# A change to a kernel

A Trainium2 kernel in Tile for eight cores. Each change is traced through the code before it is run; then its result is given, and at the end why.

## The inputs

From the reference program:

~~~python
D_MODEL = 1024
BATCH = 1
SEQ = 2048
DEPTH = 1
CHUNK = 64
GMLP_BLOCK = 128
SB_QBLOCK = 128
MIX_WIDTH = D_MODEL
WIDTH_A = MIX_WIDTH // 2
WIDTH_B = MIX_WIDTH - WIDTH_A
HEAD_DIM = 64
HEADS_A = WIDTH_A // HEAD_DIM
HEADS_B = WIDTH_B // HEAD_DIM
IN_WIDTH = 3 * WIDTH_A + 4 * WIDTH_B
DEEPNORM_ALPHA = (2 * DEPTH) ** 0.25
DEEPNORM_BETA = (8 * DEPTH) ** -0.25
LN_EPS = 1e-5
kernel_name = "hybrid_gmlp_stickbreaking_deepnorm_adaln"
_first_inputs = setup_float32
_narrow_inputs = setup_float32
_drawn_inputs = setup_float32
def setup_float32(seed: int = 0) -> dict:
    key = jax.random.key(0)
    ks = jax.random.split(key, 12)
    f32 = jnp.float32
    x = jax.random.normal(ks[0], (BATCH, SEQ, D_MODEL), f32)
    c = jax.random.normal(ks[1], (BATCH, D_MODEL), f32)
    w_ada = jax.random.normal(ks[2], (DEPTH, D_MODEL, 3 * D_MODEL), f32) * (0.1 * D_MODEL ** -0.5)
    b_ada = jax.random.normal(ks[3], (DEPTH, 3 * D_MODEL), f32) * 0.02
    w_in = jax.random.normal(ks[4], (DEPTH, D_MODEL, IN_WIDTH), f32) * D_MODEL ** -0.5
    ln_v_g = 1.0 + 0.02 * jax.random.normal(ks[5], (DEPTH, WIDTH_A), f32)
    ln_v_b = 0.02 * jax.random.normal(ks[6], (DEPTH, WIDTH_A), f32)
    w_spatial = jax.random.normal(ks[7], (DEPTH, HEADS_A, GMLP_BLOCK, GMLP_BLOCK), f32) * GMLP_BLOCK ** -0.5
    b_spatial = 1.0 + 0.02 * jax.random.normal(ks[8], (DEPTH, HEADS_A, GMLP_BLOCK), f32)
    w_out = jax.random.normal(ks[9], (DEPTH, MIX_WIDTH, D_MODEL), f32) * (MIX_WIDTH ** -0.5 * DEEPNORM_BETA)
    ln_g = 1.0 + 0.02 * jax.random.normal(ks[10], (DEPTH, D_MODEL), f32)
    ln_b = 0.02 * jax.random.normal(ks[11], (DEPTH, D_MODEL), f32)
    return {"x": x, "c": c, "w_ada": w_ada, "b_ada": b_ada, "w_in": w_in,
            "ln_v_g": ln_v_g, "ln_v_b": ln_v_b, "w_spatial": w_spatial, "b_spatial": b_spatial,
            "w_out": w_out, "ln_g": ln_g, "ln_b": ln_b}
def setup_float32(seed=0):
    import zlib
    import numpy as np
    out = dict(_first_inputs(seed))
    spreads = {}
    factors = {'b_ada': 4.771,
     'ln_v_g': 8.0,
     'ln_v_b': 8.0,
     'b_spatial': 8.0,
     'ln_g': 2.923,
     'ln_b': 2.83}
    for name, (base, spread) in spreads.items():
        noise = np.random.default_rng([zlib.crc32(name.encode()), seed]).standard_normal(out[name].shape)
        drawn = base * np.exp(spread * noise) if base else spread * noise
        out[name] = __import__('jax').numpy.asarray(drawn.astype(out[name].dtype))
    for name, factor in factors.items():
        out[name] = (out[name] * factor).astype(out[name].dtype)
    return out
def setup_float32(seed=0):
    out = dict(_narrow_inputs(seed))
    wider = {'ln_v_g': 6.09, 'ln_v_b': 5.61, 'b_spatial': 5.46, 'ln_g': 3.28, 'ln_b': 3.29}
    for name, times in wider.items():
        mean = out[name].mean()
        out[name] = (mean + times * (out[name] - mean)).astype(out[name].dtype)
    return out
def setup_float32(seed=0):
    import zlib
    import numpy as np
    out = dict(_drawn_inputs(seed))
    spreads = {}
    factors = {}
    for name, (base, spread) in spreads.items():
        noise = np.random.default_rng([zlib.crc32(name.encode()), seed]).standard_normal(out[name].shape)
        drawn = base * np.exp(spread * noise) if base else spread * noise
        out[name] = __import__('jax').numpy.asarray(drawn.astype(out[name].dtype))
    for name, factor in factors.items():
        out[name] = (out[name] * factor).astype(out[name].dtype)
    return out
def setup_inputs():
    return {k: jnp.asarray(v).astype(jnp.bfloat16) for k, v in setup_float32(0).items()}
~~~

## The kernel

This version passes the check below.

~~~python
import concourse.bass as bass
import concourse.tile as tile
from concourse import mybir
from concourse.libnrt import PhysicalAddress
from concourse.replica_groups import get_dma_mask_from_physical, logical_to_physical_core_id
BF = mybir.dt.bfloat16
F32 = mybir.dt.float32
I32 = mybir.dt.int32
AF = mybir.ActivationFunctionType
OP = mybir.AluOpType
AX = mybir.AxisListType
ET = mybir.EngineType
GROUPS = [list(range(8))]
ALPHA = 2.0 ** 0.25
ALPHA_HI = 1.1875
EPS = 1e-5
def input_shard_spec():
    ax = ("core_a", "core_b", "hbm")
    return {
        "w_ada": (None, None, ax),
        "b_ada": (None, ax),
        "ln_v_g": (None, ax),
        "ln_v_b": (None, ax),
        "w_spatial": (None, ax, None, None),
        "b_spatial": (None, ax, None),
    }
def rsqrt(nc, pool, var, n, tag):
    ve = pool.tile([128, n], F32, name=f"ve_{tag}")
    nc.vector.tensor_scalar(ve[:], var, 0.0, EPS, OP.max, OP.add)
    sh = pool.tile([128, n], I32, name=f"sh_{tag}")
    nc.vector.tensor_scalar(sh[:], ve[:].bitcast(I32), 1, None, OP.arith_shift_right)
    y = pool.tile([128, n], F32, name=f"y_{tag}")
    nc.vector.tensor_scalar(y[:].bitcast(I32), sh[:], -1.0, float(0x5F3759DF), OP.mult, OP.add)
    t = pool.tile([128, n], F32, name=f"t_{tag}")
    for _ in range(2):
        nc.vector.tensor_tensor(t[:], y[:], y[:], OP.mult)
        nc.vector.tensor_tensor(t[:], t[:], ve[:], OP.mult)
        nc.vector.tensor_scalar(t[:], t[:], -0.5, 1.5, OP.mult, OP.add)
        nc.vector.tensor_tensor(y[:], y[:], t[:], OP.mult)
    return y
def to_rank0(tc, dst, src, sem_name):
    with tc.collective(replica_groups=GROUPS, shared_outs=[dst], sems=1, alternate_barrier_sems=True) as cc:
        for arm in tc.SwitchCoreId([ET.Pool]):
            me = arm.logical % 8
            phys = [logical_to_physical_core_id(arm.logical - me + r, arm.node_id_4) for r in range(8)]
            masks = [get_dma_mask_from_physical(p, phys[0]) for p in phys]
            pa = PhysicalAddress.from_phys(phys[0], node_id=arm.node_id_4)
            cc.remote_dma(dst[:, me, :], src, remote_sem=cc.sems[0], pid=pa.pnc, routing_id=pa.rid, dma_engine_mask=masks[me])
            if me == 0:
                cc.wait_inc(cc.sems[0], sum(m.bit_count() for m in masks), acquire=[dst])
def kernel(tc: tile.TileContext, ins: dict, outs: list) -> None:
    nc = tc.nc
    with (
        tc.sbuf_pool(name="const", bufs=1) as cp,
        tc.sbuf_pool(name="work", bufs=3) as wp,
        tc.psum_pool(name="ps", bufs=1) as pp,
        tc.manual_schedule(engines={ET.PE, ET.Activation, ET.DVE, ET.SP}),
    ):
        body(tc, nc, ins, outs, cp, wp, pp)
def body(tc, nc, ins, outs, cp, wp, pp):
    out = outs[0]
    mm = nc.tensor.matmul
    dve = nc.vector
    act = nc.scalar
    x = ins["x"][0]
    w_in = ins["w_in"][0]
    w_out = ins["w_out"][0]
    early = tc.sbuf_pool(name="early", bufs=1)
    ep = early.__enter__()
    crow = cp.tile([8, 128], BF, name="crow")
    bada = cp.tile([3, 128], BF, name="bada")
    wada = ep.tile([128, 8, 384], BF, name="wada")
    nc.sync.dma_start(out=crow[:], in_=ins["c"][0].rearrange("(k p) -> k p", p=128))
    nc.sync.dma_start(out=bada[:], in_=ins["b_ada"][0].rearrange("(j p) -> j p", p=128))
    nc.sync.dma_start(out=wada[:], in_=ins["w_ada"][0].rearrange("(k p) n -> p k n", p=128))
    wt = ep.tile([128, 8, 448], BF, name="wt")
    w_in_v = w_in.rearrange("(k p) n -> p k n", p=128)
    def load_w(i, sec):
        return nc.sync.dma_start(out=wt[:, :, i * 64 : (i + 1) * 64], in_=w_in_v[:, :, bass.ds(pid * 64 + sec * 512, 64)])
    xs = ep.tile([128, 16, 1024], BF, name="xs")
    def load_x(t):
        return nc.sync.dma_start(out=xs[:, t : t + 2, :], in_=x[t * 128 : (t + 2) * 128, :].rearrange("(t p) d -> p t d", p=128))
    load_x(0)
    pid = nc.partition_id()
    load_w(0, 3)
    load_w(1, 4)
    load_x(2)
    ident = cp.tile([128, 128], BF, name="ident")
    nc.gpsimd.memset(ident[:], 0.0)
    nc.gpsimd.affine_select(out=ident[:], in_=ident[:], pattern=[[-1, 128]], compare_op=OP.not_equal,
                            fill=1.0, base=0, channel_multiplier=1)
    ones = cp.tile([128, 128], BF, name="ones")
    dve.memset(ones[:], 1.0)
    kT = cp.tile([128, 2048], BF, name="kT")
    qT = cp.tile([128, 2048], BF, name="qT")
    dve.memset(kT[64:128, :], 0.0)
    dve.memset(qT[64:128, :], 0.0)
    vpad = cp.tile([128, 16, 128], BF, name="vpad")
    dve.memset(vpad[:, :, 0:64], 0.0)
    warm = cp.tile([1, 1], F32, name="warm")
    dve.memset(warm[:], 0.0)
    act.activation(warm[:], warm[:], AF.Softplus)
    ptc = pp.tile([128, 8], BF, name="ptc", tag="misc", bufs=1)
    nc.tensor.transpose(ptc[:], crow[:], ident[:8, :8])
    cT = cp.tile([128, 8], BF, name="cT")
    dve.tensor_copy(cT[:], ptc[:])
    pm = pp.tile([128, 3], F32, name="pm", tag="misc", bufs=1)
    for j in range(3):
        mm(pm[:, j : j + 1], bada[:], ident[:3, j : j + 1], start=True, stop=False)
        for k in range(8):
            mm(pm[:, j : j + 1], wada[:, k, j * 128 : (j + 1) * 128], cT[:, k : k + 1], start=False, stop=(k == 7))
    modr = cp.tile([128, 3], F32, name="modr")
    gate_inst = dve.tensor_copy(modr[:], pm[:])
    modall = cp.tile([128, 8, 3], F32, name="modall")
    with tc.collective(replica_groups=GROUPS, shared_outs=[modall[:]], sems=1) as cc:
        inc = cc.remote_dma_broadcast_einops(modall[:], modr[:], remote_sem=cc.sems[0], repeat="R p f -> S p R f")
        cc.wait_inc(cc.sems[0], inc, acquire=[modall[:]])
    modf = modall[:].rearrange("p r f -> p (r f)")
    late_loads = [load_x(4), load_x(6), load_w(4, 0), load_w(5, 1), load_w(6, 5)]
    late_loads += [load_x(8), load_x(10), load_x(12), load_x(14), load_w(2, 2), load_w(3, 6)]
    for ld in late_loads:
        tc.add_manual_dep(ld.ins, gate_inst.ins.name, mybir.DependencyInfo(mybir.DependencyClass.Sync, mybir.DependencyReason.DATA), reason="queue order")
    lnvg = cp.tile([128, 64], BF, name="lnvg")
    lnvb = cp.tile([128, 64], BF, name="lnvb")
    wsp = cp.tile([128, 128], BF, name="wsp")
    bsp = cp.tile([128, 1], BF, name="bsp")
    nc.sync.dma_start(out=lnvg[:], in_=ins["ln_v_g"][0].partition_broadcast(128))
    nc.sync.dma_start(out=lnvb[:], in_=ins["ln_v_b"][0].partition_broadcast(128))
    nc.sync.dma_start(out=wsp[:], in_=ins["w_spatial"][0, 0])
    nc.sync.dma_start(out=bsp[:], in_=ins["b_spatial"][0, 0].rearrange("(p o) -> p o", o=1))
    wo = cp.tile([128, 8, 1024], BF, name="wo")
    nc.sync.dma_start(out=wo[0:64], in_=w_out[0:512, :].rearrange("(h p) n -> p h n", p=64))
    nc.sync.dma_start(out=wo[64:128], in_=w_out[512:1024, :].rearrange("(h p) n -> p h n", p=64))
    xr = cp.tile([128, 2, 1024], BF, name="xr")
    for c in range(4):
        nc.sync.dma_start(out=xr[(c % 2) * 64 : (c % 2) * 64 + 64, c // 2, :], in_=x[bass.ds(pid * 64 + c * 512, 64), :])
    lng = cp.tile([128, 512], BF, name="lng")
    lnb = cp.tile([128, 512], BF, name="lnb")
    for nh in range(2):
        for dst, nm in ((lng, "ln_g"), (lnb, "ln_b")):
            nc.sync.dma_start(out=dst[nh * 64 : nh * 64 + 64, :], in_=ins[nm][0, nh * 512 : (nh + 1) * 512].partition_broadcast(64))
    cs = cp.tile([128, 16, 128], BF, name="cs")
    nc.gpsimd.memset(cs[:, :, 0:64], 0.0)
    nc.gpsimd.memset(cs[:, :, 64:128], 1.0)
    for b in (64, 96):
        v = cs[:, :, b : b + 32]
        nc.gpsimd.affine_select(out=v, in_=v, pattern=[[1, 16], [-1, 32]], compare_op=OP.is_gt, fill=0.0, base=0, channel_multiplier=0)
    for b in (64, 96):
        v = kT[b : b + 16, :].rearrange("p (t f) -> p t f", f=128)
        nc.gpsimd.affine_select(out=v, in_=v, pattern=[[-1, 16], [0, 128]], compare_op=OP.not_equal,
                                fill=-1.0, base=0, channel_multiplier=1)
    tri = cp.tile([128, 128], BF, name="tri")
    nc.gpsimd.memset(tri[:], -1.0)
    nc.gpsimd.affine_select(out=tri[:], in_=tri[:], pattern=[[-1, 128]], compare_op=OP.is_ge,
                            fill=0.0, base=0, channel_multiplier=1)
    neg = cp.tile([128, 128], BF, name="neg")
    nc.gpsimd.memset(neg[:], 0.0)
    nc.gpsimd.affine_select(out=neg[:], in_=neg[:], pattern=[[1, 128]], compare_op=OP.is_gt,
                            fill=-1.0e30, base=0, channel_multiplier=-1)
    onesc = cp.tile([128, 128], BF, name="onesc")
    nc.gpsimd.memset(onesc[:], 1.0 / 128.0)
    ida = []
    for i, val in enumerate((ALPHA_HI, ALPHA - ALPHA_HI)):
        a = cp.tile([128, 128], BF, name=f"ida{i}")
        nc.gpsimd.tensor_scalar(a[:], ident[:], val, None, OP.mult)
        ida.append(a)
    pair = cp.tile([128, 128], F32, name="pair")
    nc.gpsimd.memset(pair[:], 0.0)
    for base in (0, 64, -64):
        nc.gpsimd.affine_select(out=pair[:], in_=pair[:], pattern=[[-1, 128]], compare_op=OP.not_equal,
                                fill=0.5, base=base, channel_multiplier=1)
    xT = cp.tile([128, 8, 2048], BF, name="xT")
    def tr(t):
        px = pp.tile([128, 8, 128], BF, name="px", tag="px", bufs=2)
        for k in range(8):
            nc.tensor.transpose(px[:, k, :], xs[:, t, k * 128 : (k + 1) * 128], ident[:])
        dst = xT[:, :, t * 128 : (t + 1) * 128]
        if t % 2 == 0 or t >= 4:
            dve.tensor_copy(dst, px[:])
        else:
            act.copy(dst, px[:])
    for t in range(4):
        tr(t)
    shT = cp.tile([128, 8], BF, name="shT")
    sc1 = cp.tile([128, 8], F32, name="sc1")
    dve.tensor_scalar(sc1[:], modf[:, 8:16], 1.0, None, OP.add)
    dve.tensor_copy(shT[:], modf[:, 0:8])
    ws = cp.tile([128, 8, 448], BF, name="ws")
    def scale_w(lo, hi, eng):
        for k in range(8):
            eng.tensor_scalar(ws[:, k, lo:hi], wt[:, k, lo:hi], sc1[:, k : k + 1], None, OP.mult)
    scale_w(0, 128, dve)
    colb = cp.tile([128, 2], F32, name="colb")
    def col_bias(g, f):
        pb = pp.tile([128, 1], F32, name="pb", tag="pp", bufs=2)
        for k in range(8):
            mm(pb[:], wt[:, k, g * 128 : (g + 1) * 128], shT[:, k : k + 1], start=(k == 0), stop=(k == 7))
        dve.tensor_copy(colb[:, g : g + 1], pb[:])
    zs = cp.tile([128, 2048], BF, name="zs")
    ug = cp.tile([128, 16, 128], BF, name="ug")
    fill = []
    L = {}
    def add(cost, f):
        fill.append((cost, f))
    def unit_col(c, g):
        cols = slice(c * 512, (c + 1) * 512)
        p = [None]
        def step(k):
            def f():
                if k == 0:
                    p[0] = pp.tile([128, 512], F32, name="pcol", tag="pp", bufs=2)
                mm(p[0][:], ws[:, k, g * 128 : (g + 1) * 128], xT[:, k, cols], start=(k == 0), stop=(k == 7))
                if k == 7:
                    L["col", g, c] = True
                    if g == 0:
                        dve.tensor_scalar(qT[0:64, cols], p[0][0:64, :], colb[0:64, 0:1], 0.125, OP.add, OP.mult)
                        dve.tensor_scalar(kT[0:64, cols], p[0][64:128, :], colb[64:128, 0:1], None, OP.add)
                    else:
                        dve.tensor_scalar(zs[:, cols], p[0][:], colb[:, 1:2], 0.5, OP.add, OP.mult)
            return f
        for k in range(8):
            add(512, step(k))
    rowb = cp.tile([128, 192], BF, name="rowb")
    def unit_row(t):
        p = [None]
        def step(j, k):
            def f():
                if j == 0 and k == 0:
                    p[0] = pp.tile([128, 2, 192], F32, name="prow", tag="pp", bufs=2)
                mm(p[0][:, j, :], xT[:, k, (t + j) * 128 : (t + j + 1) * 128], ws[:, k, 256:448], start=(k == 0), stop=False)
                if k == 7:
                    mm(p[0][:, j, :], onesc[:], rowb[:], start=False, stop=True)
                    if j == 1:
                        dve.tensor_copy(ug[:, t : t + 2, :], p[0][:, :, 0:128])
                        dve.tensor_copy(vpad[:, t : t + 2, 64:128], p[0][:, :, 128:192])
            return f
        for j in range(2):
            for k in range(8):
                add(192, step(j, k))
    shB = ep.tile([128, 8, 128], BF, name="shB")
    def bias_rows():
        pbr = pp.tile([128, 192], F32, name="pbr", tag="pp", bufs=2)
        for k in range(8):
            mm(pbr[:], shB[:, k, :], wt[:, k, 256:448], start=(k == 0), stop=(k == 7))
        dve.tensor_copy(rowb[:], pbr[:])
    def bias_z():
        col_bias(1, None)
    lp = [None]
    def gate_diag():
        dg = L["dg"] = ep.tile([128, 8, 128], BF, name="dg")
        for j in range(8):
            dve.tensor_scalar(dg[:, j, :], ident[:], modf[:, 16 + j : 17 + j], None, OP.mult)
    gb = L["gb"] = cp.tile([128, 1024], BF, name="gb")
    def gate_rows(n):
        pg = pp.tile([128, 512], F32, name="pg", tag="pp", bufs=2)
        mm(pg[:], ones[:], L["dg"][:, n * 4 : n * 4 + 4, :], start=True, stop=True)
        dve.tensor_scalar(gb[:, n * 512 : (n + 1) * 512], pg[:], 1.0, None, OP.add)
    def late_loads2():
        early.__exit__(None, None, None)
        late = tc.sbuf_pool(name="late", bufs=1, reuse_waits="tile")
        lp[0] = late.__enter__()
        L["pool"] = late
        L["yall"] = []
        for i in range(2):
            ya = lp[0].tile([128, 8, 512], BF, name=f"yall{i}")
            nc.gpsimd.memset(ya[:], 0.0)
            L["yall"].append(ya)
        L.update(wog=wo, xr=xr, lng=lng, lnb=lnb)
    def scale_wo(i):
        h, s = i // 2, slice((i % 2) * 512, (i % 2) * 512 + 512)
        dve.tensor_tensor(wo[:, h, s], wo[:, h, s], L["gb"][:, s], OP.mult)
    mixT = cp.tile([128, 2048], BF, name="mixT")
    def gmlp_a():
        l = lp[0]
        act.activation(ug[:, :, 64:128], ug[:, :, 64:128], AF.Gelu_apprx_tanh)
        act.activation(ug[:, :, 0:64], ug[:, :, 0:64], AF.Gelu_apprx_tanh)
    def gmlp_stats():
        l = lp[0]
        va = ug[:, :, 64:128]
        st = l.tile([128, 2, 16], F32, name="st")
        sqf = l.tile([128, 16, 64], F32, name="sqf")
        dve.tensor_reduce(st[:, 0, :], va, AX.X, OP.add)
        dve.tensor_tensor(sqf[:], va, va, OP.mult)
        dve.tensor_reduce(st[:, 1, :], sqf[:], AX.X, OP.add)
        stall = l.tile([128, 8, 32], F32, name="stall")
        with tc.collective(replica_groups=GROUPS, shared_outs=[stall[:]], sems=1) as cc:
            inc = cc.remote_dma_broadcast_einops(stall[:], st[:].rearrange("p a b -> p (a b)"), remote_sem=cc.sems[0],
                                                 repeat="R p f -> S p R f")
            cc.wait_inc(cc.sems[0], inc, acquire=[stall[:]])
        nc.gpsimd.memset(wsp[0:64, 64:128], 0.0)
        bspf = l.tile([128, 1], F32, name="bspf")
        nc.gpsimd.tensor_copy(bspf[:], bsp[:])
        L["bspf"] = bspf
        L["wspT"] = l.tile([128, 128], BF, name="wspT")
        L["pgate"] = l.tile([128, 16, 64], BF, name="pgate")
        L["stall"] = stall
    def gmlp_b():
        l = lp[0]
        stall = L["stall"]
        va = ug[:, :, 64:128]
        tot = l.tile([128, 32], F32, name="tot")
        dve.tensor_reduce(tot[:], stall[:].rearrange("p r f -> p f r"), AX.X, OP.add)
        dve.tensor_scalar(tot[:], tot[:], 1.0 / 512.0, None, OP.mult)
        mu = tot[:, 0:16]
        var = l.tile([128, 16], F32, name="var")
        dve.tensor_tensor(var[:], mu, mu, OP.mult)
        dve.tensor_tensor(var[:], tot[:, 16:32], var[:], OP.subtract)
        rstd = rsqrt(nc, l, var[:], 16, "v")
        vh = l.tile([128, 16, 64], F32, name="vh")
        vhb = l.tile([128, 16, 64], BF, name="vhb")
        B3 = [128, 16, 64]
        dve.tensor_tensor(vh[:], va, mu.unsqueeze(2).to_broadcast(B3), OP.subtract)
        dve.tensor_tensor(vh[:], vh[:], rstd[:].unsqueeze(2).to_broadcast(B3), OP.mult)
        dve.tensor_tensor(vh[:], vh[:], lnvg[:].unsqueeze(1).to_broadcast(B3), OP.mult)
        dve.tensor_tensor(vhb[:], vh[:], lnvb[:].unsqueeze(1).to_broadcast(B3), OP.add)
        L["vhb"] = vhb
    def gmlp_w():
        pw = pp.tile([128, 128], BF, name="pw", tag="px", bufs=2)
        nc.tensor.transpose(pw[:], wsp[:], ident[:])
        dve.tensor_copy(L["wspT"][:], pw[:])
    def gmlp_mix(h):
        pg_ = L["pgate"]
        pmx = pp.tile([128, 8, 64], F32, name="pmx", tag="px", bufs=2)
        mm(pmx[:], L["wspT"][:], L["vhb"][:, h * 8 : (h + 1) * 8, :], start=True, stop=True)
        dve.scalar_tensor_tensor(pg_[:, h * 8 : (h + 1) * 8, :], pmx[:], L["bspf"][:], ug[:, h * 8 : (h + 1) * 8, 0:64],
                                 OP.add, OP.mult)
    def gmlp_t(h):
        pg_ = L["pgate"]
        pt = pp.tile([64, 8, 128], BF, name="pt", tag="px", bufs=2)
        for j in range(8):
            nc.tensor.transpose(pt[:, j, :], pg_[:, h * 8 + j, :], ident[:])
        cols = slice(h * 1024, (h + 1) * 1024)
        dve.tensor_tensor(mixT[0:64, cols], pt[:].rearrange("p a b -> p (a b)"), zs[0:64, cols], OP.mult)
    def silu(c):
        cols = slice(c * 512, (c + 1) * 512)
        th = wp.tile([128, 512], F32, name="th", bufs=2)
        act.activation(th[:], zs[:, cols], AF.Tanh)
        dve.scalar_tensor_tensor(zs[:, cols], th[:], 1.0, zs[:, cols], OP.add, OP.mult)
    col_bias(0, None)
    unit_col(0, 0)
    for _, f in fill:
        f()
    fill.clear()
    gate_diag()
    def weave(*units):
        lists = []
        for u in units:
            n = len(fill)
            u()
            lists.append(fill[n:])
            del fill[n:]
        items = [((i + 0.5) / len(l), j, e) for j, l in enumerate(lists) for i, e in enumerate(l)]
        fill.extend(e for *_, e in sorted(items, key=lambda z: z[:2]))
    def unit_tr(lo, hi):
        for t in range(lo, hi):
            add(1024, lambda t=t: tr(t))
    unit_tr(4, 8)
    add(0, lambda: dve.tensor_copy(shB[:], shT[:].unsqueeze(2).to_broadcast([128, 8, 128])))
    unit_col(1, 0)
    add(0, lambda: scale_w(256, 448, dve))
    unit_tr(8, 10)
    add(1536, bias_rows)
    weave(lambda: unit_tr(10, 12), lambda: [unit_row(t) for t in (0, 2)])
    unit_col(2, 0)
    add(512, lambda: gate_rows(0))
    weave(lambda: unit_tr(12, 16), lambda: [unit_row(t) for t in (4, 6)])
    unit_col(3, 0)
    add(512, lambda: gate_rows(1))
    add(0, lambda: scale_w(128, 256, dve))
    for t in range(8, 16, 2):
        unit_row(t)
    add(0, bias_z)
    add(0, late_loads2)
    add(0, gmlp_a)
    unit_col(3, 1)
    add(0, gmlp_stats)
    for c in (2, 0):
        unit_col(c, 1)
    add(0, gmlp_b)
    unit_col(1, 1)
    total = sum(c for c, _ in fill)
    sps = {}
    pcs = {}
    def colsum(c, t, first, last):
        off = max(0, t - 4 * c) * 128
        if first:
            pcs[c] = pp.tile([128, 512], F32, name="pc", tag=("pc", "misc")[c % 2], bufs=1)
        mm(pcs[c][:, off:], cs[:, t, :], sps[c, t][:], start=first, stop=last)
        if last:
            pc = pcs[c]
            cols = slice(c * 512, (c + 1) * 512)
            dve.tensor_copy(qT[64:96, cols], pc[64:96, :])
            hi = wp.tile([128, 512], BF, name="hi", bufs=2)
            dve.tensor_copy(hi[96:128, :], pc[96:128, :])
            dve.tensor_tensor(qT[96:128, cols], pc[96:128, :], hi[96:128, :], OP.subtract)
    def order(c):
        return [*range(4 * c, 4 * c + 4), *range(0, 4 * c)]
    blocks = [(c, t) for c in (0, 1, 3, 2) for t in order(c)]
    done = 0.0
    pend = []
    nwo = 0
    for i, (c, t) in enumerate(blocks):
        if t == 4 * c:
            slack = 1500
            while ("col", 0, c) not in L or slack > 0:
                slack -= 0 if ("col", 0, c) not in L else fill[0][0]
                cost, f = fill.pop(0)
                f()
                done += cost
        off = max(0, t - 4 * c) * 128
        pz = pp.tile([128, 512], F32, name="pzA", tag="pz", bufs=2)
        diag = t >= 4 * c
        mm(pz[:, off:], kT[:, t * 128 : (t + 1) * 128], qT[:, c * 512 + off : (c + 1) * 512], start=True, stop=not diag)
        if diag:
            mm(pz[:, off : off + 128], ident[:], neg[:], start=False, stop=True)
        sp = cp.tile([128, 512 - off], BF, name=f"sp_{c}_{t}")
        sps[c, t] = sp
        act.activation(sp[:], pz[:, off:], AF.Softplus)
        pend.append((c, t, t == 4 * c, t == order(c)[-1]))
        goal = total * (i + 1) / len(blocks)
        while fill and done < goal:
            cost, f = fill.pop(0)
            f()
            done += cost
        if i >= 20 and nwo < 16:
            scale_wo(nwo)
            nwo += 1
        if len(pend) > 3:
            colsum(*pend.pop(0))
    for _, f in fill:
        f()
    for p in pend:
        colsum(*p)
    while nwo < 16:
        scale_wo(nwo)
        nwo += 1
    gmlp_w()
    pzn = [0]
    pos = {}
    posn = [0]
    def av(c, t, w, off, first, last):
        if first:
            posn[0] += 1
            pos[c] = pp.tile([128, 512], F32, name="po", tag=("pc", "misc")[posn[0] % 2], bufs=1)
        mm(pos[c][:, off:], vpad[:, t, :], w[:, off:], start=first, stop=last)
        if last:
            cols = slice(c * 512, (c + 1) * 512)
            dve.tensor_tensor(mixT[64:128, cols], pos[c][64:128, :], zs[64:128, cols], OP.mult)
            a2a(c)
    recvs = {}
    def a2a(c):
        recv = lp[0].tile([128, 8, 64], BF, name=f"recv{c}")
        recvs[c] = recv
        src = mixT[:, c * 512 : (c + 1) * 512].rearrange("p (s f) -> p s f", f=64)
        with tc.collective(replica_groups=GROUPS, shared_outs=[recv[:]], sems=1) as cc:
            inc = cc.remote_dma_broadcast_einops(recv[:], src, remote_sem=cc.sems[0], rearrange="R p S f -> S p R f")
            cc.wait_inc(cc.sems[0], inc, acquire=[recv[:]])
    pys = {}
    def residual(c):
        py = pp.tile([128, 512], F32, name="py", tag="px", bufs=2)
        pys[c] = py
        for nh in range(2):
            for i in range(2):
                mm(py[nh * 64 : nh * 64 + 64, :], ida[i][:, (c % 2) * 64 : (c % 2) * 64 + 64], L["xr"][:, c // 2, nh * 512 : (nh + 1) * 512],
                   start=(i == 0), stop=False)
    def outproj(c):
        py = pys[c]
        l = lp[0]
        for h in range(8):
            for nh in range(2):
                mm(py[nh * 64 : nh * 64 + 64, :], recvs[c][:, h, :], L["wog"][:, h, nh * 512 : (nh + 1) * 512], start=False, stop=(h == 7))
        bst = l.tile([128, 6], F32, name=f"bst{c}")
        mv = l.tile([128, 2], F32, name=f"mv{c}")
        dve.bn_stats(bst[:], py[:])
        dve.bn_aggr(mv[:], bst[:])
        dve.scalar_tensor_tensor(mv[:, 1:2], mv[:, 0:1], mv[:, 0:1], mv[:, 1:2], OP.mult, OP.add)
        L["mv", c] = mv
    def norm(c):
        l = lp[0]
        py = pys[c]
        ps = pp.tile([128, 2], F32, name="pst", tag="pz", bufs=2)
        mm(ps[:], pair[:], L["mv", c][:], start=True, stop=True)
        me = l.tile([128, 2], F32, name=f"me{c}")
        dve.tensor_copy(me[:], ps[:])
        t1 = l.tile([128, 512], F32, name="t1", bufs=2)
        dve.scalar_tensor_tensor(t1[:], py[:], me[:, 0:1], L["lng"][:], OP.subtract, OP.mult)
        var = l.tile([128, 1], F32, name=f"var{c}")
        dve.tensor_tensor(var[:], me[:, 0:1], me[:, 0:1], OP.mult)
        dve.tensor_tensor(var[:], me[:, 1:2], var[:], OP.subtract)
        rs = rsqrt(nc, l, var[:], 1, f"o{c}")
        y = l.tile([128, 512], BF, name="yo", bufs=2)
        dve.scalar_tensor_tensor(y[:], t1[:], rs[:], L["lnb"][:], OP.mult, OP.add)
        yall = L["yall"][0]
        L["yall"].reverse()
        to_rank0(tc, yall[:], y[:], f"y{c}")
        for nh in range(2):
            nc.sync.dma_start(
                out=out[0, c * 512 : (c + 1) * 512, nh * 512 : (nh + 1) * 512].rearrange("(r p) n -> p r n", p=64),
                in_=yall[nh * 64 : nh * 64 + 64],
            )
    border = [3, 2, 0, 1]
    bl = [(c, t) for c in border for t in order(c)]
    events = {0: [lambda: silu(3)], 1: [lambda: silu(2)], 2: [lambda: silu(0)], 3: [lambda: silu(1)],
              6: [lambda: gmlp_mix(1)], 7: [lambda: gmlp_mix(0)], 10: [lambda: gmlp_t(1)], 11: [lambda: gmlp_t(0)],
              20: [lambda: residual(3)], 23: [lambda: outproj(3)], 26: [lambda: norm(3)],
              32: [lambda: residual(2)], 34: [lambda: outproj(2)], 36: [lambda: norm(2)],
              37: [lambda: residual(0)], 39: [lambda: outproj(0)]}
    pend = []
    for i, (c, t) in enumerate(bl):
        off = max(0, t - 4 * c) * 128
        pzn[0] += 1
        pz = pp.tile([128, 512], F32, name="pzB", tag=("pz", "pp")[pzn[0] % 2], bufs=2)
        mm(pz[:, off:], kT[:, t * 128 : (t + 1) * 128], qT[:, c * 512 + off : (c + 1) * 512], start=True, stop=False)
        diag = t >= 4 * c
        mm(pz[:, off:], tri[:], sps[c, t][:], start=False, stop=not diag)
        if diag:
            mm(pz[:, off : off + 128], ident[:], neg[:], start=False, stop=True)
        w = wp.tile([128, 512], BF, name="w", bufs=4)
        act.activation(w[:, off:], pz[:, off:], AF.Exp)
        pend.append((c, t, w, off, t == 4 * c, t == order(c)[-1]))
        if len(pend) > 3:
            av(*pend.pop(0))
        for e in events.get(i, ()):
            e()
    for p in pend:
        av(*p)
    norm(0)
    residual(1)
    outproj(1)
    norm(1)
    L["pool"].__exit__(None, None, None)
~~~

## The check

Each version is built for the chip and then run in the instruction-level simulator with its race detector on. The run must end, and the outputs must be finite and agree with the reference within bounds. A version can fail by a data race, a semaphore race, a deadlock, NaN or inf, wrong values, a read of memory that it has not written, or a refusal by the build. The simulator fills memory that was never written with NaN and refuses most reads of bytes that still belong to an earlier tile. Tile gives a tile its slot at its first write; tiles of one tag take their slots in the order in which the code first writes them, while other ready work may be reordered; a deadlock over slots is found when the kernel is built.

## Change 1, to the kernel above

~~~diff
--- before.py
+++ after.py
@@ -10,6 +10,8 @@
 OP = mybir.AluOpType
 AX = mybir.AxisListType
 ET = mybir.EngineType
+PIECES = [(0, 512), (512, 512), (1024, 512), (1536, 256), (1792, 256)]
+XSLOT = [(0, 0), (0, 64), (1, 0), (1, 64), (1, 96)]
 GROUPS = [list(range(8))]
 ALPHA = 2.0 ** 0.25
 ALPHA_HI = 1.1875
@@ -38,7 +40,7 @@
         nc.vector.tensor_scalar(t[:], t[:], -0.5, 1.5, OP.mult, OP.add)
         nc.vector.tensor_tensor(y[:], y[:], t[:], OP.mult)
     return y
-def to_rank0(tc, dst, src, sem_name):
+def to_rank0(tc, dst, src):
     with tc.collective(replica_groups=GROUPS, shared_outs=[dst], sems=1, alternate_barrier_sems=True) as cc:
         for arm in tc.SwitchCoreId([ET.Pool]):
             me = arm.logical % 8
@@ -132,13 +134,15 @@
     nc.sync.dma_start(out=wo[0:64], in_=w_out[0:512, :].rearrange("(h p) n -> p h n", p=64))
     nc.sync.dma_start(out=wo[64:128], in_=w_out[512:1024, :].rearrange("(h p) n -> p h n", p=64))
     xr = cp.tile([128, 2, 1024], BF, name="xr")
-    for c in range(4):
-        nc.sync.dma_start(out=xr[(c % 2) * 64 : (c % 2) * 64 + 64, c // 2, :], in_=x[bass.ds(pid * 64 + c * 512, 64), :])
-    lng = cp.tile([128, 512], BF, name="lng")
-    lnb = cp.tile([128, 512], BF, name="lnb")
-    for nh in range(2):
-        for dst, nm in ((lng, "ln_g"), (lnb, "ln_b")):
-            nc.sync.dma_start(out=dst[nh * 64 : nh * 64 + 64, :], in_=ins[nm][0, nh * 512 : (nh + 1) * 512].partition_broadcast(64))
+    for (q0, n), (j, p0) in zip(PIECES, XSLOT):
+        nc.sync.dma_start(out=xr[p0 : p0 + n // 8, j, :], in_=x[bass.ds(pid * (n // 8) + q0, n // 8), :])
+    lns = {}
+    for G in (2, 4):
+        P, NW = 128 // G, 1024 // G
+        for nm in ("ln_g", "ln_b"):
+            dst = lns[nm, G] = cp.tile([128, NW], BF, name=f"{nm}{G}")
+            for g in range(G):
+                nc.sync.dma_start(out=dst[g * P : (g + 1) * P, :], in_=ins[nm][0, g * NW : (g + 1) * NW].partition_broadcast(P))
     cs = cp.tile([128, 16, 128], BF, name="cs")
     nc.gpsimd.memset(cs[:, :, 0:64], 0.0)
     nc.gpsimd.memset(cs[:, :, 64:128], 1.0)
@@ -164,18 +168,23 @@
         a = cp.tile([128, 128], BF, name=f"ida{i}")
         nc.gpsimd.tensor_scalar(a[:], ident[:], val, None, OP.mult)
         ida.append(a)
-    pair = cp.tile([128, 128], F32, name="pair")
-    nc.gpsimd.memset(pair[:], 0.0)
-    for base in (0, 64, -64):
-        nc.gpsimd.affine_select(out=pair[:], in_=pair[:], pattern=[[-1, 128]], compare_op=OP.not_equal,
-                                fill=0.5, base=base, channel_multiplier=1)
+    pairs = {}
+    for G in (2, 4):
+        pr = pairs[G] = cp.tile([128, 128], F32, name=f"pair{G}")
+        nc.gpsimd.memset(pr[:], 0.0)
+        for g in range(1 - G, G):
+            nc.gpsimd.affine_select(out=pr[:], in_=pr[:], pattern=[[-1, 128]], compare_op=OP.not_equal,
+                                    fill=1.0 / G, base=g * (128 // G), channel_multiplier=1)
     xT = cp.tile([128, 8, 2048], BF, name="xT")
     def tr(t):
         px = pp.tile([128, 8, 128], BF, name="px", tag="px", bufs=2)
         for k in range(8):
             nc.tensor.transpose(px[:, k, :], xs[:, t, k * 128 : (k + 1) * 128], ident[:])
         dst = xT[:, :, t * 128 : (t + 1) * 128]
-        if t % 2 == 0 or t >= 4:
+        if t == 3:
+            dve.tensor_copy(dst[:, 0:5, :], px[:, 0:5, :])
+            act.copy(dst[:, 5:8, :], px[:, 5:8, :])
+        elif t % 2 == 0 or t >= 4:
             dve.tensor_copy(dst, px[:])
         else:
             act.copy(dst, px[:])
@@ -252,7 +261,7 @@
             dve.tensor_scalar(dg[:, j, :], ident[:], modf[:, 16 + j : 17 + j], None, OP.mult)
     gb = L["gb"] = cp.tile([128, 1024], BF, name="gb")
     def gate_rows(n):
-        pg = pp.tile([128, 512], F32, name="pg", tag="pp", bufs=2)
+        pg = pp.tile([128, 512], F32, name="pg", tag=("misc", "pc")[n], bufs=1)
         mm(pg[:], ones[:], L["dg"][:, n * 4 : n * 4 + 4, :], start=True, stop=True)
         dve.tensor_scalar(gb[:, n * 512 : (n + 1) * 512], pg[:], 1.0, None, OP.add)
     def late_loads2():
@@ -262,10 +271,10 @@
         L["pool"] = late
         L["yall"] = []
         for i in range(2):
-            ya = lp[0].tile([128, 8, 512], BF, name=f"yall{i}")
+            ya = lp[0].tile([128, 4096], BF, name=f"yall{i}")
             nc.gpsimd.memset(ya[:], 0.0)
             L["yall"].append(ya)
-        L.update(wog=wo, xr=xr, lng=lng, lnb=lnb)
+        L.update(wog=wo, xr=xr)
     def scale_wo(i):
         h, s = i // 2, slice((i % 2) * 512, (i % 2) * 512 + 512)
         dve.tensor_tensor(wo[:, h, s], wo[:, h, s], L["gb"][:, s], OP.mult)
@@ -342,6 +351,10 @@
         f()
     fill.clear()
     gate_diag()
+    gate_rows(0)
+    gate_rows(1)
+    for G in (2, 4):
+        nc.gpsimd.tensor_scalar(lns["ln_g", G][:], lns["ln_g", G][:], 1.0 / 16.0, None, OP.mult)
     def weave(*units):
         lists = []
         for u in units:
@@ -362,22 +375,19 @@
     add(1536, bias_rows)
     weave(lambda: unit_tr(10, 12), lambda: [unit_row(t) for t in (0, 2)])
     unit_col(2, 0)
-    add(512, lambda: gate_rows(0))
     weave(lambda: unit_tr(12, 16), lambda: [unit_row(t) for t in (4, 6)])
     unit_col(3, 0)
-    add(512, lambda: gate_rows(1))
     add(0, lambda: scale_w(128, 256, dve))
     for t in range(8, 16, 2):
         unit_row(t)
     add(0, bias_z)
     add(0, late_loads2)
     add(0, gmlp_a)
-    unit_col(3, 1)
+    unit_col(0, 1)
     add(0, gmlp_stats)
-    for c in (2, 0):
+    for c in (1, 2, 3):
         unit_col(c, 1)
     add(0, gmlp_b)
-    unit_col(1, 1)
     total = sum(c for c, _ in fill)
     sps = {}
     pcs = {}
@@ -395,7 +405,7 @@
             dve.tensor_tensor(qT[96:128, cols], pc[96:128, :], hi[96:128, :], OP.subtract)
     def order(c):
         return [*range(4 * c, 4 * c + 4), *range(0, 4 * c)]
-    blocks = [(c, t) for c in (0, 1, 3, 2) for t in order(c)]
+    blocks = [(c, t) for c in range(4) for t in order(c)]
     done = 0.0
     pend = []
     nwo = 0
@@ -435,97 +445,114 @@
         scale_wo(nwo)
         nwo += 1
     gmlp_w()
-    pzn = [0]
-    pos = {}
-    posn = [0]
-    def av(c, t, w, off, first, last):
+    def av(p, t, w, off, first, last):
+        q0, n = PIECES[p]
         if first:
-            posn[0] += 1
-            pos[c] = pp.tile([128, 512], F32, name="po", tag=("pc", "misc")[posn[0] % 2], bufs=1)
-        mm(pos[c][:, off:], vpad[:, t, :], w[:, off:], start=first, stop=last)
+            L["po", p] = pp.tile([128, 512], F32, name="po", tag=("pc", "misc")[p % 2], bufs=1)
+        po = L["po", p]
+        mm(po[:, off:n], vpad[:, t, :], w[:, off:n], start=first, stop=last)
         if last:
-            cols = slice(c * 512, (c + 1) * 512)
-            dve.tensor_tensor(mixT[64:128, cols], pos[c][64:128, :], zs[64:128, cols], OP.mult)
-            a2a(c)
+            cols = slice(q0, q0 + n)
+            dve.tensor_tensor(mixT[64:128, cols], po[64:128, 0:n], zs[64:128, cols], OP.mult)
+            a2a(p)
     recvs = {}
-    def a2a(c):
-        recv = lp[0].tile([128, 8, 64], BF, name=f"recv{c}")
-        recvs[c] = recv
-        src = mixT[:, c * 512 : (c + 1) * 512].rearrange("p (s f) -> p s f", f=64)
+    def a2a(p):
+        q0, n = PIECES[p]
+        recv = recvs[p] = lp[0].tile([128, 8, n // 8], BF, name=f"recv{p}")
+        src = mixT[:, q0 : q0 + n].rearrange("p (s f) -> p s f", s=8)
         with tc.collective(replica_groups=GROUPS, shared_outs=[recv[:]], sems=1) as cc:
             inc = cc.remote_dma_broadcast_einops(recv[:], src, remote_sem=cc.sems[0], rearrange="R p S f -> S p R f")
             cc.wait_inc(cc.sems[0], inc, acquire=[recv[:]])
     pys = {}
-    def residual(c):
-        py = pp.tile([128, 512], F32, name="py", tag="px", bufs=2)
-        pys[c] = py
-        for nh in range(2):
-            for i in range(2):
-                mm(py[nh * 64 : nh * 64 + 64, :], ida[i][:, (c % 2) * 64 : (c % 2) * 64 + 64], L["xr"][:, c // 2, nh * 512 : (nh + 1) * 512],
-                   start=(i == 0), stop=False)
-    def outproj(c):
-        py = pys[c]
+    def dims(p):
+        rp = PIECES[p][1] // 8
+        G = 128 // rp
+        return rp, G, 1024 // G
+    def residual(p):
+        rp, G, NW = dims(p)
+        j, p0 = XSLOT[p]
+        py = pys[p] = pp.tile([128, 512], F32, name="py", tag="px", bufs=2)
+        for i in range(2):
+            for g in range(G):
+                mm(py[g * rp : (g + 1) * rp, 0:NW], ida[i][:, p0 : p0 + rp], xr[:, j, g * NW : (g + 1) * NW], start=(i == 0), stop=False)
+    def outproj(p):
+        rp, G, NW = dims(p)
+        py = pys[p]
         l = lp[0]
         for h in range(8):
-            for nh in range(2):
-                mm(py[nh * 64 : nh * 64 + 64, :], recvs[c][:, h, :], L["wog"][:, h, nh * 512 : (nh + 1) * 512], start=False, stop=(h == 7))
-        bst = l.tile([128, 6], F32, name=f"bst{c}")
-        mv = l.tile([128, 2], F32, name=f"mv{c}")
-        dve.bn_stats(bst[:], py[:])
+            for g in range(G):
+                mm(py[g * rp : (g + 1) * rp, 0:NW], recvs[p][:, h, :], wo[:, h, g * NW : (g + 1) * NW], start=False, stop=(h == 7))
+        bst = l.tile([128, 6], F32, name=f"bst{p}")
+        mv = l.tile([128, 2], F32, name=f"mv{p}")
+        dve.bn_stats(bst[:], py[:, 0:NW])
         dve.bn_aggr(mv[:], bst[:])
         dve.scalar_tensor_tensor(mv[:, 1:2], mv[:, 0:1], mv[:, 0:1], mv[:, 1:2], OP.mult, OP.add)
-        L["mv", c] = mv
-    def norm(c):
+        L["mv", p] = mv
+    def norm(p):
+        q0, n = PIECES[p]
+        rp, G, NW = dims(p)
         l = lp[0]
-        py = pys[c]
+        py = pys[p]
         ps = pp.tile([128, 2], F32, name="pst", tag="pz", bufs=2)
-        mm(ps[:], pair[:], L["mv", c][:], start=True, stop=True)
-        me = l.tile([128, 2], F32, name=f"me{c}")
+        mm(ps[:], pairs[G][:], L["mv", p][:], start=True, stop=True)
+        me = l.tile([128, 2], F32, name=f"me{p}")
         dve.tensor_copy(me[:], ps[:])
+        nv = l.tile([128, 1], F32, name=f"nv{p}")
+        sh = l.tile([128, 1], I32, name=f"sh{p}")
+        rs = l.tile([128, 1], F32, name=f"rs{p}")
+        b = l.tile([128, 1], F32, name=f"b{p}")
+        dve.scalar_tensor_tensor(nv[:], me[:, 0:1], me[:, 0:1], me[:, 1:2], OP.mult, OP.subtract)
         t1 = l.tile([128, 512], F32, name="t1", bufs=2)
-        dve.scalar_tensor_tensor(t1[:], py[:], me[:, 0:1], L["lng"][:], OP.subtract, OP.mult)
-        var = l.tile([128, 1], F32, name=f"var{c}")
-        dve.tensor_tensor(var[:], me[:, 0:1], me[:, 0:1], OP.mult)
-        dve.tensor_tensor(var[:], me[:, 1:2], var[:], OP.subtract)
-        rs = rsqrt(nc, l, var[:], 1, f"o{c}")
+        dve.scalar_tensor_tensor(t1[:, 0:NW], py[:, 0:NW], me[:, 0:1], lns["ln_g", G][:], OP.subtract, OP.mult)
+        dve.tensor_scalar(nv[:], nv[:], 0.0, EPS, OP.min, OP.subtract)
+        dve.tensor_scalar(sh[:], nv[:].bitcast(I32), 0x7FFFFFFF, 1, OP.bitwise_and, OP.logical_shift_right)
+        dve.tensor_scalar(rs[:].bitcast(I32), sh[:], -1.0, float(0x5F3759DF), OP.mult, OP.add)
+        for c3 in (3.0, 12.0):
+            dve.scalar_tensor_tensor(b[:], rs[:], rs[:], nv[:], OP.mult, OP.mult)
+            dve.scalar_tensor_tensor(rs[:], b[:], c3, rs[:], OP.add, OP.mult)
         y = l.tile([128, 512], BF, name="yo", bufs=2)
-        dve.scalar_tensor_tensor(y[:], t1[:], rs[:], L["lnb"][:], OP.mult, OP.add)
+        dve.scalar_tensor_tensor(y[:, 0:NW], t1[:, 0:NW], rs[:], lns["ln_b", G][:], OP.mult, OP.add)
         yall = L["yall"][0]
         L["yall"].reverse()
-        to_rank0(tc, yall[:], y[:], f"y{c}")
-        for nh in range(2):
+        yv = yall[:, 0 : 8 * NW].rearrange("p (r n) -> p r n", r=8)
+        to_rank0(tc, yv, y[:, 0:NW])
+        for g in range(G):
             nc.sync.dma_start(
-                out=out[0, c * 512 : (c + 1) * 512, nh * 512 : (nh + 1) * 512].rearrange("(r p) n -> p r n", p=64),
-                in_=yall[nh * 64 : nh * 64 + 64],
+                out=out[0, q0 : q0 + n, g * NW : (g + 1) * NW].rearrange("(r p) n -> p r n", r=8),
+                in_=yv[g * rp : (g + 1) * rp],
             )
-    border = [3, 2, 0, 1]
-    bl = [(c, t) for c in border for t in order(c)]
-    events = {0: [lambda: silu(3)], 1: [lambda: silu(2)], 2: [lambda: silu(0)], 3: [lambda: silu(1)],
-              6: [lambda: gmlp_mix(1)], 7: [lambda: gmlp_mix(0)], 10: [lambda: gmlp_t(1)], 11: [lambda: gmlp_t(0)],
-              20: [lambda: residual(3)], 23: [lambda: outproj(3)], 26: [lambda: norm(3)],
-              32: [lambda: residual(2)], 34: [lambda: outproj(2)], 36: [lambda: norm(2)],
-              37: [lambda: residual(0)], 39: [lambda: outproj(0)]}
+    def order_p(p):
+        q0, n = PIECES[p]
+        d = q0 // 128
+        return [*range(d, d + n // 128), *range(0, d)]
+    bl = [(p, t) for p in range(len(PIECES)) for t in order_p(p)]
+    events = {0: [lambda: silu(0)], 1: [lambda: silu(1)], 2: [lambda: silu(2)], 3: [lambda: silu(3)],
+              7: [lambda: gmlp_mix(0)], 8: [lambda: gmlp_mix(1)], 10: [lambda: gmlp_t(0)], 12: [lambda: gmlp_t(1)],
+              14: [lambda: residual(0)], 17: [lambda: outproj(0)], 19: [lambda: norm(0)],
+              20: [lambda: residual(1)], 22: [lambda: outproj(1)], 24: [lambda: norm(1)],
+              27: [lambda: residual(2)], 32: [lambda: outproj(2)], 35: [lambda: norm(2)],
+              42: [lambda: residual(3)], 46: [lambda: outproj(3)], 50: [lambda: norm(3)], 51: [lambda: residual(4)]}
     pend = []
-    for i, (c, t) in enumerate(bl):
-        off = max(0, t - 4 * c) * 128
-        pzn[0] += 1
-        pz = pp.tile([128, 512], F32, name="pzB", tag=("pz", "pp")[pzn[0] % 2], bufs=2)
-        mm(pz[:, off:], kT[:, t * 128 : (t + 1) * 128], qT[:, c * 512 + off : (c + 1) * 512], start=True, stop=False)
-        diag = t >= 4 * c
-        mm(pz[:, off:], tri[:], sps[c, t][:], start=False, stop=not diag)
+    for i, (p, t) in enumerate(bl):
+        q0, n = PIECES[p]
+        c, cc0 = q0 // 512, q0 % 512
+        off = max(0, t * 128 - q0)
+        offc = max(0, t - 4 * c) * 128
+        diag = t * 128 >= q0
+        pz = pp.tile([128, 512], F32, name="pzB", tag=("pz", "pp")[i % 2], bufs=2)
+        mm(pz[:, off:n], kT[:, t * 128 : (t + 1) * 128], qT[:, q0 + off : q0 + n], start=True, stop=False)
+        mm(pz[:, off:n], tri[:], sps[c, t][:, cc0 + off - offc : cc0 + n - offc], start=False, stop=not diag)
         if diag:
             mm(pz[:, off : off + 128], ident[:], neg[:], start=False, stop=True)
         w = wp.tile([128, 512], BF, name="w", bufs=4)
-        act.activation(w[:, off:], pz[:, off:], AF.Exp)
-        pend.append((c, t, w, off, t == 4 * c, t == order(c)[-1]))
+        act.activation(w[:, off:n], pz[:, off:n], AF.Exp)
+        pend.append((p, t, w, off, t * 128 == q0, t == order_p(p)[-1]))
         if len(pend) > 3:
             av(*pend.pop(0))
         for e in events.get(i, ()):
             e()
-    for p in pend:
-        av(*p)
-    norm(0)
-    residual(1)
-    outproj(1)
-    norm(1)
+    for a in pend:
+        av(*a)
+    outproj(4)
+    norm(4)
     L["pool"].__exit__(None, None, None)
~~~

### Trace

1. The diff, hunk by hunk.
 - `PIECES`, `XSLOT`: five column pieces, widths 512, 512, 512, 256, 256.
 - `to_rank0` loses an unused argument.
 - `xr` loads follow `XSLOT`; `lns` has four tiles (G = 2, 4); `pairs` has two F32 tiles.
 - `tr(3)`: its `px` copy is split between DVE and ACT.
 - `gate_rows`: tags `misc` and `pc`, now called right after `gate_diag`.
 - `yall` becomes `[128, 4096]`.
 - `ln_g` tiles are scaled by 1/16 on Pool.
 - `unit_col(·, 1)` order is 0, 1, 2, 3; `blocks` order is 0, 1, 2, 3.
 - `av`, `a2a`, `residual`, `outproj`, `norm` work by piece; `norm` has an inline reciprocal root.
 - `bl`, `events` and the tail are rescheduled; piece order is 0 to 4.

2. `xr`. Rows per core are 64, 64, 64, 32, 32. Slot 0 fills partitions 0-63 and 64-127; slot 1 fills 0-63, 64-95 and 96-127. Every partition is written, so `residual`'s contraction over 128 partitions reads no hole. `ida[i][:, p0 : p0 + rp]` picks those rows; for piece 4 it picks columns 96-127. Closed.

3. `lns` and `pairs`. For G = 4, P = 32 and NW = 256: four DMAs fill partitions 0-127. The pair loop `range(1 - G, G)` gives bases -96 to 96 in steps of 32 with fill 0.25, so a partition averages the four groups holding the same row. For G = 2 the bases are -64, 0, 64 with fill 0.5, as before. The const pool grows by 1 KiB for the `lns` tiles and 512 bytes for the second pair; the growth is small.

4. `tr(3)`. One `px` tile is 8 × 128 × 2 = 2048 bytes, a whole bank. Do DVE and ACT read one bank at once? The Trainium skill's PSUM page counts two reads as a collision. Tile's bank tracker serializes a same-bank pair of two engines within one tensor, so the ACT read is ordered against the DVE read. The halves 0:5 and 5:8 cover all eight rows of `xT`. Closed.

5. `gate_rows`. `misc` last held `pm`, which was read by `modr`'s copy long before. `pc` has no earlier tile. `L["dg"]` is written by `gate_diag` just before, and `ones` by the memset. `gb` is complete before `scale_wo` first reads it at i >= 20. The tags still sum to misc 1, pc 1, px 2, pp 2, pz 2 = 8 banks. Closed.

6. The reciprocal root. `nv` is mean² − E[y²] = −var; then min(0) minus EPS gives −(var + eps). Masking the sign and shifting gives the usual seed. With v = var + eps, the first pass gives y(3 − v·y²) = 2·y1. The second gives b = −4·v·y1², and (12 − 4·v·y1²)·2·y1 = 16·y2. The factor 16 cancels against the exact 1/16 on `ln_g`. The mask is the integer `0x7FFFFFFF`; the Trainium skill's page on DVE scalar operands says a raw-bit immediate is a raw 32-bit pattern. How the builder encodes it is not printed. The value closes.

7. Phase A order. `blocks` takes c = 0, 1, 2, 3; `unit_col(c, 0)` comes in the same order, so `L["col", 0, c]` is set as needed. `pcs[c]` alternates `pc` and `misc`, and the pieces of one c end before c + 2 starts. Closed.

8. Score slices in phase B. Piece 3 (q0 1536, c 3, cc0 0): t = 13 has off 128, offc 128, slice 0:128 of a 384-wide `sp`. Piece 4 (cc0 256): t = 14 has off 0, offc 256, slice 0:256 of a 256-wide `sp`; t = 13 gives 128:384; t = 15 gives off 128, offc 384, slice 0:128 of 128. All are inside their tiles and match the columns. `diag` is false for t = 12, 13 in piece 4, where every key precedes the queries. Closed.

9. `bl` has 4 + 8 + 12 + 14 + 16 = 54 items; pieces start at i = 0, 4, 12, 24, 38. The `av` lag: `pend` has length 4 first at i = 3, which pops item 0. So `av` of item i − 3 runs at trip i, before `events[i]`.

10. First trips. Piece 0 is items 0 to 3 (`order_p(0)` is [0, 1, 2, 3]). Item 3 carries last = True and is popped at i = 6. There `av` writes `mixT[64:128, 0:512]` and calls `a2a(0)`, whose source is `mixT[:, q0 : q0 + n]`, that is all 128 partitions of columns 0-511. Who writes partitions 0-63 of those columns by then?

11. The writers of `mixT`: `av` writes partitions 64-127 only, and `gmlp_t(h)` writes `mixT[0:64, cols]` with cols 0:1024 for h = 0. No memset touches `mixT`. `events` has `10: [lambda: gmlp_t(0)]`, four trips after i = 6; even `gmlp_mix(0)` sits at 7. So the code issues the read of `mixT[0:64, 0:512]` before its only write.

12. Could Tile put the write first? Tile derives dependencies from the traced order: the collective's read comes first, so the later `gmlp_t(0)` write becomes a write after read and must wait. PE and DVE are also under `manual_schedule`. The order before the change was different: piece 3 came first, its last item was 15, so its exchange came at i = 18, after both transposes at 10 and 11. The new order moved the exchange to 6 and left the transposes at 10 and 12. Nothing closes this: on every core, `a2a(0)` sends 64 partitions that were never written.

13. The other exchanges. Piece 1's last item is 11, popped at i = 14; columns 512-1023 were written at i = 10. Piece 2 goes at i = 26, piece 3 at 40, piece 4 after the loop; `gmlp_t(1)` at 12 covers them. Only piece 0 is early.

14. `px` slots: `pw`, two `pmx`, two `pt`, then `py` at 14, 20, 27, 42, 51; `norm` 0 at 19, 1 at 24, 2 at 35, 3 at 50. At most one residual is open at a time, so no slot cycle. `outproj(0)` at 17 follows `a2a(0)`.

15. Output path. `yv` for G = 4 is `yall[:, 0:2048]` as [128, 8, 256]; the store of group g reads 32 partitions, which matches 256 rows as 8 × 32. The memset covers the whole tile on the other cores. The bank quadrants for `py` at 0, 32, 64, 96 are separate, and each gets its own start at i = 0. Closed.

16. Weighing. One fault is certain on every schedule: the exchange of piece 0 at i = 6 reads `mixT[0:64, 0:512]`, whose first write is at i = 10. The fill there is NaN, which would next travel through `recvs[0]` into `outproj(0)`, but the read itself comes first. The mask encoding in step 6 is only an open point. The forecast is a failure by a read of memory that was never written.

Verdict before the run: it reads memory that it has not written, or goes out of bounds (chance of passing: 3 in 100).

### Result

The version read memory that it had not written, or went out of bounds.

~~~text
concourse.bass_interp.WorkerFailure: Worker process crashed during simulation: 3 (exit code 1), 6 (exit code 1), 7 (exit code 1)
Worker 3 raised RuntimeError: Attempt to read data for sbuf tensor mixT_347 (id: 48) accessed memory that's partially uninitialized
(The other workers' errors are in this exception's `raised`, and on stderr.)
~~~

## Trying a fix

Steps 10 to 12 found it: worker 3 names `mixT_347`, the tile whose partitions 0-63 `a2a(0)` reads at trip 6. A repair must trace `gmlp_mix(0)` and `gmlp_t(0)` by trip 5, since `av` precedes the events of its trip; this keeps the new piece order.

~~~diff
--- before.py
+++ after.py
@@ -528,5 +528,5 @@
     bl = [(p, t) for p in range(len(PIECES)) for t in order_p(p)]
     events = {0: [lambda: silu(0)], 1: [lambda: silu(1)], 2: [lambda: silu(2)], 3: [lambda: silu(3)],
-              7: [lambda: gmlp_mix(0)], 8: [lambda: gmlp_mix(1)], 10: [lambda: gmlp_t(0)], 12: [lambda: gmlp_t(1)],
+              4: [lambda: gmlp_mix(0)], 5: [lambda: gmlp_t(0)], 8: [lambda: gmlp_mix(1)], 12: [lambda: gmlp_t(1)],
               14: [lambda: residual(0)], 17: [lambda: outproj(0)], 19: [lambda: norm(0)],
               20: [lambda: residual(1)], 22: [lambda: outproj(1)], 24: [lambda: norm(1)],
~~~

`gmlp_t(0)` at trip 5 fills `mixT[0:64, 0:1024]` before the exchange at trip 6, and `silu(0)` and `silu(1)` at trips 0 and 1 already cover the `zs` columns it reads. The `px` order becomes `pw`, `pmx`, `pt`, `pmx`, `pt`; every tile is read before its slot is needed two tiles later. The remaining risk is a hidden fault in the new norm, such as the mask encoding, or in the partial `yall` exchange. A pass is likelier. Chance of passing: 84 in 100.

The patched version passed the check.

The run confirms that the order of `gmlp_t(0)` and the first exchange was the fault; the patched version was not run on a chip. The patch cures it: the first exchange now waits for the write of `gmlp_t(0)`, which it has to do. It gives up the later place of that side work among the score items. The bound of trip 5 holds only while `av` precedes the events and calls the exchange at once. Running each trip's events before its `av` pop would let `gmlp_t(0)` stand at trip 6, and issuing the exchange later would also be a repair. No run tested the mask or the partial `yall` exchange alone.

## Why change 1 failed

The deciding rule is that Tile takes its dependencies from the traced order. A read traced before the buffer's first write has no writer to wait for, and the later write can only wait behind the read.

A chip would be harmed too (not run): the sent half would hold whatever lay in SBUF, and `outproj(0)` would multiply it into the output.

Before the change, piece 3 going first protected the same call in `av`.

The trace in hindsight. The forecast was right, by the right cause. Steps 10 to 12 decided it, and they hold.

The open doubt of step 6 over `0x7FFFFFFF` is settled for the simulator: the patched version keeps that line and passes. The shared `px` copy of step 4 passes too, as far as the check goes. The slots of step 14 were run to the end in the patched order, in which `pmx` and `pt` alternate; change 1 itself was built without a deadlock over slots.

To carry over. When a change reorders the pieces of a pipelined loop whose side work hangs on fixed trip numbers, recompute for each piece the trip at which its buffer is sent and check that every partition of the slice has its writer issued earlier.
